# A change to a kernel

A Trainium2 kernel in Tile. Each change is traced through the code before it is run; then its result is given, and at the end why.

## The inputs

From the reference program:

~~~python
D_MODEL = 2048
BATCH = 1
SEQ = 512
DEPTH = 1
HEAD_DIM = 128
N_HEADS_A = D_MODEL // 256
N_KV_A = max(1, N_HEADS_A // 4)
N_HEADS_B = D_MODEL // 256
GRID_W = 64
NA_ROWS = 8
NA_COLS = 16
Q_BLOCK = 128
ROPE_THETA = 10000.0
ROPE_AXIS_DIM = HEAD_DIM // 2
D_FF = -(-(8 * D_MODEL) // (3 * 256)) * 256
NORM_EPS = 1e-6
IN_SPLITS = (
    N_HEADS_A * HEAD_DIM,
    N_KV_A * HEAD_DIM,
    N_KV_A * HEAD_DIM,
    N_HEADS_B * HEAD_DIM,
    N_HEADS_B * HEAD_DIM,
    N_HEADS_B * HEAD_DIM,
    D_MODEL,
    D_MODEL,
)
D_IN = sum(IN_SPLITS)
kernel_name = "hybrid_gqa_natten_gated_encoder_block"
_drawn_inputs = setup_inputs
def setup_inputs(seed: int = 0) -> dict:
    key = jax.random.key(seed)
    ks = jax.random.split(key, 20)
    f32 = jnp.float32
    D = D_MODEL
    def w(k, shape, fan_in):
        return jax.random.normal(k, shape, f32) * (fan_in ** -0.5)
    def gain(k, shape):
        return 1.0 + 0.05 * jax.random.normal(k, shape, f32)
    return {
        "x": jax.random.normal(ks[0], (BATCH, SEQ, D), f32),
        "c": jax.random.normal(ks[1], (BATCH, D), f32),
        "w_ada": w(ks[2], (DEPTH, D, 6 * D), D) * 0.5,
        "b_ada": 0.02 * jax.random.normal(ks[3], (DEPTH, 6 * D), f32),
        "norm1_w": gain(ks[4], (DEPTH, D)),
        "w_in": w(ks[5], (DEPTH, D, D_IN), D),
        "q_norm_w": gain(ks[6], (DEPTH, HEAD_DIM)),
        "k_norm_w": gain(ks[7], (DEPTH, HEAD_DIM)),
        "nat_rpb": 0.1 * jax.random.normal(ks[8], (DEPTH, N_HEADS_B, 2 * NA_ROWS - 1, 2 * NA_COLS - 1), f32),
        "w_oa": w(ks[9], (DEPTH, N_HEADS_A * HEAD_DIM, D), N_HEADS_A * HEAD_DIM),
        "w_ob": w(ks[10], (DEPTH, N_HEADS_B * HEAD_DIM, D), N_HEADS_B * HEAD_DIM),
        "w_out": w(ks[11], (DEPTH, D, D), D),
        "norm2_w": gain(ks[12], (DEPTH, D)),
        "w_ffn_gate": w(ks[13], (DEPTH, D, D_FF), D),
        "w_ffn_up": w(ks[14], (DEPTH, D, D_FF), D),
        "w_ffn_down": w(ks[15], (DEPTH, D_FF, D), D_FF),
        "final_w": gain(ks[16], (D,)),
    }
def setup_inputs(seed=0):
    import zlib
    import numpy as np
    out = dict(_drawn_inputs(seed))
    spreads = {}
    factors = {'b_ada': 3.074,
     'norm1_w': 8.0,
     'q_norm_w': 8.0,
     'k_norm_w': 8.0,
     'nat_rpb': 8.0,
     'norm2_w': 3.782}
    for name, (base, spread) in spreads.items():
        noise = np.random.default_rng([zlib.crc32(name.encode()), seed]).standard_normal(out[name].shape)
        drawn = base * np.exp(spread * noise) if base else spread * noise
        out[name] = __import__('jax').numpy.asarray(drawn.astype(out[name].dtype))
    for name, factor in factors.items():
        out[name] = (out[name] * factor).astype(out[name].dtype)
    return out
~~~

## The kernel

This version passes the check below. Parts that the changes do not touch are left out, as marked.

~~~python
import functools
import itertools
from contextlib import ExitStack
import numpy as np
import concourse.bass as bass
import concourse.tile as tile
from concourse import mybir
from concourse._compat import with_exitstack
from concourse.masks import make_identity
F32 = mybir.dt.float32
F32R = mybir.dt.float32r
AF = mybir.ActivationFunctionType
ALU = mybir.AluOpType
AX = mybir.AxisListType
P = 128
D = 2048
T = 512
NT = T // P
KT = D // P
HD = 128
GRID_W = 64
ROWS = T // GRID_W
WIN = 16
HALF = WIN // 2
DFF = 5632
FT = DFF // P
EPS = 1e-6
SCALE = HD ** -0.5
NEG = -1.0e30
QA, KA, VA, QB, KB, VB, GA, GB = 0, 1024, 1280, 1536, 2560, 3584, 4608, 6656
RPB_R, RPB_C = 2 * ROWS - 1, 2 * WIN - 1
TB_PAD = 240
TB_LEN = 945
TB_RUN = 720
def token_order(a):
    n, d = a.shape
    return np.ascontiguousarray(a.reshape(ROWS, GRID_W, d).transpose(1, 0, 2)).reshape(n, d)
def grid_order(a):
    n, d = a.shape
    return np.ascontiguousarray(a.reshape(GRID_W, ROWS, d).transpose(1, 0, 2)).reshape(n, d)
def rope_tables():
    t = np.arange(T)
    row = (t // GRID_W).astype(np.float32)
    col = (t % GRID_W).astype(np.float32)
    ax = HD // 2
    inv = (np.float32(10000.0) ** (-np.arange(0, ax, 2, dtype=np.float32) / np.float32(ax))).astype(np.float32)
    ang = np.concatenate([row[:, None] * inv[None], col[:, None] * inv[None]], axis=-1).astype(np.float32)
    cos = np.repeat(np.cos(ang).astype(np.float32), 2, axis=1)
    sin = np.repeat(np.sin(ang).astype(np.float32), 2, axis=1)
    sin[:, 0::2] *= -1.0
    both = np.concatenate([token_order(cos), token_order(sin)], axis=1)
    return np.ascontiguousarray(both.reshape(NT, P, 2 * HD).transpose(1, 0, 2)).reshape(P, NT * 2 * HD)
def window_masks():
    def block(i, b0, b1):
        m = np.full((P, (b1 - b0) * P), NEG, np.float32)
        for p in range(P):
            col = i * WIN + p // ROWS
            cs = min(max(col - HALF, 0), GRID_W - WIN)
            for kc in range((i + b0) * WIN, (i + b1) * WIN):
                if cs <= kc < cs + WIN:
                    o = (kc - (i + b0) * WIN) * ROWS
                    m[p, o:o + ROWS] = 0.0
        return m
    return np.concatenate([block(1, -1, 2), block(0, 0, 2), block(NT - 1, -1, 1)], axis=1)
@with_exitstack
def encoder_block(ctx: ExitStack, tc, xp, c, w_mod, w_gmod, b_ada, norm1_w, w_in, q_norm_w, k_norm_w, tb,
                  w_oa, w_ob, w_out, norm2_w, w_gate, w_up, w_down, final_w, rope, wmask, out):
    nc = tc.nc
    V, S, G = nc.vector, nc.scalar, nc.gpsimd
    const = ctx.enter_context(tc.tile_pool(name="const", bufs=1))
    small = ctx.enter_context(tc.tile_pool(name="small", bufs=4))
    ps = ctx.enter_context(tc.tile_pool(name="ps", bufs=1, space=bass.MemoryType.PSUM))
    edge = ctx.enter_context(tc.tile_pool(name="edge", bufs=1, side="right"))
    edge.tile([P, 56], F32, name="edge")
    wp = tc.alloc_tile_pool(name="wp", bufs=3, side="right")
    io = tc.alloc_tile_pool(name="io", bufs=3, side="right")
    wbufs = {"raw": 4, "w": 3, "pad": 0, "at": 0}
    def wtile(tag):
        at = wbufs["at"]
        return wp.tile([P, 1024 + wbufs["pad"]], F32R, tag=tag, name=tag, bufs=wbufs["w"])[:, at:at + 1024]
    dram = ctx.enter_context(tc.tile_pool(name="dram", bufs=1, space=bass.MemoryType.DRAM))
    def bank(tag):
        return ps.tile([P, 512], F32, tag=tag, name=tag, bufs={"mm": 4, "S": 2, "T": 1, "Y": 1}[tag])
    const.tile([P, 88], F32, name="left_edge")
    ident = const.tile([P, P], F32, name="ident")
    make_identity(nc, ident)
    ones = const.tile([P, P], F32, name="ones")
    V.memset(ones, 1.0)
    ones_r = const.tile([P, P], F32R, name="ones_r")
    V.tensor_copy(ones_r, ones)
    def split(hi, lo, src, eng=V):
        ins = S.activation(hi, src, AF.Copy)
        if wbufs.get("pin"):
            tc.keep_in_program_order(ins)
        eng.tensor_sub(lo, src, hi)
    def pair(pool, tag, width, bufs):
        return (pool.tile([P, width], F32R, tag=tag + "h", name=tag + "h", bufs=bufs),
                pool.tile([P, width], F32R, tag=tag + "l", name=tag + "l", bufs=bufs))
    def mm3(o, lh, ll, rh, rl, start, stop, **kw):
        nc.tensor.matmul(o, lh, rh, start=start, stop=False, **kw)
        nc.tensor.matmul(o, lh, rl, start=False, stop=False, **kw)
        nc.tensor.matmul(o, ll, rh, start=False, stop=stop, **kw)
    def unit(w, k0, nk, c0, ncol, buf=()):
        pool, tag, bufs = buf or (wp, "raw", wbufs["raw"])
        raw = pool.tile([P, 1024], F32, tag=tag, name=tag, bufs=bufs)
        r3 = raw[:, :nk * ncol].rearrange("p (k n) -> p k n", k=nk)
        nc.sync.dma_start(r3, w[k0 * P:(k0 + nk) * P, c0:c0 + ncol].rearrange("(k p) n -> p k n", p=P))
        return raw[:, :nk * ncol], r3
    def wsplit(w, k0, nk, c0, ncol, eng=V):
        raw, _ = unit(w, k0, nk, c0, ncol)
        hi, lo = wtile("whi"), wtile("wlo")
        split(hi[:, :nk * ncol], lo[:, :nk * ncol], raw, eng)
        v = lambda t: t[:, :nk * ncol].rearrange("p (k n) -> p k n", k=nk)
        return v(hi), v(lo)
    bg = []
    later = []
    between = []
    def step():
        if between:
            (between.pop(0) or (lambda: None))()
    def pump():
        while later:
            later.pop(0)()
        if bg:
            try:
                next(bg[0])
            except StopIteration:
                bg.pop(0)
                pump()
    def form1(ws, c0, g, xs, banks, evac, eng=V):
        nk = 8 // g
        n = len(xs)
        for k0 in range(0, n, nk):
# ... lines 134 to 143 left out
        for wi, bs in enumerate(banks):
            for j in range(g):
                evac(wi, j, bs[j])
    def form2(w, c0, xs, evac, r0=0, eng=V, tiles=range(NT), tags=("mm",) * NT):
        n = len(xs)
        banks = {i: bank(t) for i, t in zip(tiles, tags)}
        for k0 in range(0, n, 2):
# ... lines 151 to 161 left out
    def rsqrt_mean(ssq, n, width):
        ms = small.tile([P, 24], F32, tag="ms", name="ms")[:, :width]
        r = small.tile([P, 24], F32, tag="rr", name="rr")[:, :width]
        t = small.tile([P, 24], F32, tag="rt", name="rt")[:, :width]
        V.tensor_scalar(ms, ssq, 1.0 / n, EPS, op0=ALU.mult, op1=ALU.add)
        S.activation(t, ms, AF.Sqrt)
        V.reciprocal(r, t)
        V.tensor_mul(t, r, r)
        V.tensor_mul(t, t, ms)
        V.tensor_scalar(t, t, -0.5, 1.5, op0=ALU.mult, op1=ALU.add)
        V.tensor_mul(r, r, t)
        return r
    def square(src, acc):
        junk = io.tile([P, 512], F32, tag="io", name="junk")
        S.activation(junk, src, AF.Square, accum_out=acc)
    def row_rstd(acc):
        ssq = small.tile([P, 1], F32, tag="ssq", name="ssq")
        V.reduce_sum(ssq, acc, axis=AX.X)
        return rsqrt_mean(ssq, D, 1)
    p_h = tc.alloc_tile_pool(name="p_h", bufs=1, side="left")
    p_cb = tc.alloc_tile_pool(name="p_cb", bufs=1, side="left")
    cb = p_cb.tile([P, D], F32, name="cb")
    p_q = tc.alloc_tile_pool(name="p_q", bufs=1, side="left")
    p_x = tc.alloc_tile_pool(name="p_x", bufs=1, side="right")
    vrow = io.tile([P, 512], F32, tag="io", name="vrow")[:112, :P]
    row = lambda ap: ap.rearrange("o (k p) -> (o k) p", p=P)
    crow = p_x.tile([1, D], F32, name="crow")
    nc.scalar.dma_start(crow, c)
    nc.scalar.dma_start(vrow[0:16], row(c))
    nc.scalar.dma_start(vrow[16:32], row(norm1_w))
    nc.scalar.dma_start(vrow[32:48], row(norm2_w))
    nc.scalar.dma_start(vrow[48:80], row(b_ada[:, 0:2 * D]))
    nc.scalar.dma_start(vrow[80:112], row(b_ada[:, 3 * D:5 * D]))
    vps = bank("Y")
    nc.tensor.transpose(vps[:, :112], vrow, ident[:112, :112])
    vec = const.tile([P, 112], F32, name="vec")
    V.tensor_copy(vec, vps[:, :112])
    cact = const.tile([P, KT], F32, name="cact")
    S.activation(cact, vec[:, 0:16], AF.Silu)
    n1, n2 = vec[:, 16:32], vec[:, 32:48]
    b_sh1, b_sc1, b_sh2, b_sc2 = (vec[:, 48 + 16 * i:64 + 16 * i] for i in range(4))
    s1 = const.tile([P, KT], F32, name="s1")
    t1 = const.tile([P, KT], F32, name="t1")
    s2 = const.tile([P, KT], F32, name="s2")
    t2 = const.tile([P, KT], F32, name="t2")
    for b_s in (b_sc1, b_sc2):
        V.tensor_scalar(b_s, b_s, 1.0, None, op0=ALU.add)
    abuf = []
    def gate_sums(g, q, acc):
        G.memset(acc, 0.0)
        col = (2 + 3 * g) * D + q * 512
        nc.sync.dma_start(acc[0:1, :], b_ada[:, col:col + 512])
        for k0 in range(0, KT, 2):
            _, r3 = unit(w_gmod, k0, 2, g * D + q * 512, 512, abuf)
            for e in range(2):
                tc.keep_in_program_order(V.scalar_tensor_tensor(
                    acc, r3[:, e], cact[:, k0 + e:k0 + e + 1], acc, op0=ALU.mult, op1=ALU.add))
            yield
    def gate_row(dst, q, acc, tag):
        hi, lo = (io.tile([P, 512], F32R, tag="io", name="ada_s") for _ in range(2))
        split(hi, lo, acc)
        y = bank(tag)
        nc.tensor.matmul(y, ones_r, hi, start=True, stop=False)
        nc.tensor.matmul(y, ones_r, lo, start=False, stop=True)
        o = io.tile([P, 512], F32, tag="io", name="ada_o")
        S.activation(o[0:1, :], y[0:1, :], AF.Copy)
        nc.sync.dma_start(dst[q], o[0:1, :])
    def gate1(q):
        acc = io.tile([P, 512], F32, tag="acc", name="acc", bufs=2)
        yield from gate_sums(0, q, acc)
        yield
        yield
        gate_row(g1_d, q, acc, "Y")
        yield
    def c_rows(cb, crow):
        for q in range(4):
            b = bank("S")
            nc.tensor.matmul(b, ones[0:1, :], crow[:, q * 512:(q + 1) * 512], start=True, stop=True)
            S.activation(cb[:, q * 512:(q + 1) * 512], b, AF.Silu)
    def ada_mod(m, k, cb, to, pool, tag, bufs):
        s, b_s, nw, t, b_t = to
        y = small.tile([P, 2, 2], F32, tag="mod", name="mod")
        for j in range(2):
            r0 = (2 * m + 1 - j) * D + k * P
            for e in range(2):
                es = slice(e * 1024, (e + 1) * 1024)
                raw = pool.tile([P, 1024], F32, tag=tag, name="araw", bufs=bufs)
                nc.sync.dma_start(raw, w_mod[r0:r0 + P, es])
                tc.keep_in_program_order(V.scalar_tensor_tensor(
                    raw, raw, 1.0, cb[:, es], op0=ALU.mult, op1=ALU.mult, accum_out=y[:, e, j:j + 1]))
                if j == 0 or e == 0:
                    yield
        with tc.high_priority():
            z = small.tile([P, 2], F32, tag="modz", name="modz")
            V.tensor_add(z, y[:, 0], y[:, 1])
            V.scalar_tensor_tensor(s[:, k:k + 1], z[:, 0:1], b_s[:, k:k + 1], nw[:, k:k + 1], op0=ALU.add, op1=ALU.mult)
            V.tensor_add(t[:, k:k + 1], z[:, 1:2], b_t[:, k:k + 1])
        yield
    def rows(dst, src):
        for q in range(4):
            nc.sync.dma_start(dst[:, q * 512:(q + 1) * 512], src[q].partition_broadcast(P).rearrange("p o d -> p (o d)"))
    st = lambda dt: p_q.tile([P, 512], dt, tag="st", name="st", bufs=2 * NT)
    q_acc = [st(F32) for _ in range(NT)]
    rp = p_q.tile([P, NT, 2, HD], F32, name="rp")
    xplace = {(i, q): f"h{8 + 2 * q + i // 2}{'hl'[i % 2]}" for i in range(NT) for q in range(3)}
    xt = [[p_h.tile([P, 512], F32, tag=xplace[i, q], name=f"xt{i}{q}") if q < 3 else
           p_x.tile([P, 512], F32, name=f"xt{i}{q}") for q in range(4)] for i in range(NT)]
    c_rows(cb, crow)
    ssq4 = small.tile([P, NT], F32, tag="ssq4", name="ssq4", bufs=1)
    mv = small.tile([P, NT, 2], F32, tag="mv", name="mv", bufs=1)
    sq = small.tile([P, NT, 2], F32, tag="sq", name="sq", bufs=1)
    for i in range(NT):
        bn = small.tile([P, 2, 6], F32, tag="bn", name="bn")
        for q in (2, 0, 3, 1):
            nc.sync.dma_start(xt[i][q], xp[i * P:(i + 1) * P, q * 512:(q + 1) * 512])
            if q < 2:
                square(xt[i][q], sq[:, i, q:q + 1])
            else:
                V.bn_stats(bn[:, q - 2], xt[i][q])
        V.bn_aggr(mv[:, i], bn)
    V.tensor_mul(ssq4, mv[:, :, 0], mv[:, :, 0])
    V.tensor_add(ssq4, ssq4, mv[:, :, 1])
    V.scalar_tensor_tensor(ssq4, ssq4, 1024.0, sq[:, :, 0], op0=ALU.mult, op1=ALU.add)
    V.tensor_add(ssq4, ssq4, sq[:, :, 1])
    r4 = rsqrt_mean(ssq4, D, NT)
    def scale_x(q):
        for i in range(NT):
            if q == 0 or i % 2:
                S.activation(xt[i][q], xt[i][q], AF.Copy, scale=r4[:, i:i + 1])
            else:
                V.tensor_scalar(xt[i][q], xt[i][q], r4[:, i:i + 1], None, op0=ALU.mult)
    scale_x(0)
    hT = []
    sg_a = [dram.tile([P, T], F32, name=f"sga{j}") for j in range(KT)]
    sg_b = [dram.tile([P, T], F32, name=f"sgb{j}") for j in range(KT)]
    keep = {GA + 512 * n: sg_a[4 * n:4 * n + 4] for n in range(4)}
    accs = {QA: q_acc} | {c0: [p_x.tile([P, T], F32, name=f"acc{c0}_{j}") for j in range(4)] for c0 in keep}
    EARLY, MID, LATE = (0, 1, 2, 4, 8, 12, 16), (0, 2, 4, 8, 12, 16), (0, 4, 8, 12, 16)
    kv_b = [bank("mm") for _ in range(NT)]
    turn = itertools.cycle("SST")
    def ada1(k):
        for _ in ada_mod(0, k, cb, (s1, b_sc1, n1, t1, b_sh1), p_x, "araw", 4):
            pass
    def h_tile(k):
        with tc.high_priority():
            tp = bank("Y")
            for i in range(NT):
                nc.tensor.transpose(tp[:, i * P:(i + 1) * P], xt[i][k // 4][:, k % 4 * P:(k % 4 + 1) * P], ident)
            hf = io.tile([P, T], F32, tag="io", name="hf")
            S.activation(hf, tp, AF.Identity, scale=s1[:, k:k + 1], bias=t1[:, k:k + 1])
            hT.append(pair(p_h, f"h{k}", T, 1))
            split(*hT[k], hf)
    kv = []
    for k in range(KT):
        if k % 2 == 0:
            whi, wlo = wsplit(w_in, k, 2, KA, 512)
        if k == 0:
            ada1(0)
        if k % 4 == 1 and k < 13:
            scale_x(k // 4 + 1)
        h_tile(k)
        if k == 0:
            ada1(1)
        for i in range(NT):
            sl = slice(i * P, (i + 1) * P)
            mm3(kv_b[i], hT[k][0][:, sl], hT[k][1][:, sl], whi[:, k % 2], wlo[:, k % 2], k == 0, k == KT - 1)
# ... lines 328 to 331 left out
        for c0, acc in accs.items():
            ends = {QA: EARLY, GA: MID}.get(c0, LATE)
            if k + 1 not in ends:
                continue
            a0 = ends[ends.index(k + 1) - 1]
            ws = {}
            for k0 in range(a0, k + 1, 2):
                m = min(2, k + 1 - k0)
                hi, lo = wsplit(w_in, k0, m, c0, 512)
                ws.update({k0 + e: (hi[:, e], lo[:, e]) for e in range(m)})
            for i in range(4):
                sl = slice(i * P, (i + 1) * P)
                b = bank(next(turn))
                for kk in range(a0, k + 1):
                    (wh, wl), (hh, hl) = ws[kk], hT[kk]
                    if c0 == QA:
                        mm3(b, hh[:, sl], hl[:, sl], wh, wl, kk == a0, kk == k)
                    else:
                        mm3(b, wh[:, sl], wl[:, sl], hh, hl, kk == a0, kk == k)
                if a0 == 0:
                    S.activation(acc[i], b, AF.Copy)
                else:
                    V.tensor_add(acc[i], acc[i], b)
                if k == KT - 1 and c0 in keep:
                    nc.sync.dma_start(keep[c0][i], acc[i])
        if k + 2 < KT:
            ada1(k + 2)
    p_x.release()
    def keep_gate(dst):
        def evac(w, j, b):
            o = io.tile([P, T], F32, tag="go", name="go", bufs=2)
            V.tensor_copy(o, b)
            nc.sync.dma_start(dst[j], o)
        return evac
    def gates(dst, base, j0, j1, eng=V):
        for j in range(j0, j1, 2):
            form1([w_in], base + j * P, 2, hT, [[bank("mm"), bank("mm")]], keep_gate(dst[j:]), eng)
    p_a = tc.alloc_tile_pool(name="p_a", bufs=1, side="right")
    nc.sync.dma_start(rp, rope.rearrange("p (i s d) -> p i s d", i=NT, s=2))
    nw = {}
    for nm, w in (("q", q_norm_w), ("k", k_norm_w)):
        nw[nm] = p_q.tile([P, HD], F32, name=f"nw{nm}")
        nc.sync.dma_start(nw[nm], w.partition_broadcast(P).rearrange("p o d -> p (o d)"))
    def head_ssq(src, nh, acc):
        for h in range(nh):
            junk = io.tile([P, 512], F32, tag="io", name="junk")[:, :HD]
            S.activation(junk, src[:, h * HD:(h + 1) * HD], AF.Square, accum_out=acc[:, h:h + 1])
    def norm_rope(src, nh, i, r, w, dst):
# ... lines 380 to 382 left out
        a, b, rot = (p_a.tile([P, 512], F32, tag="rt", name="rt", bufs=3) for _ in range(3))
# ... lines 384 to 390 left out
        tp = bank("T")
        for h in range(nh):
            nc.tensor.transpose(tp[:, h * P:(h + 1) * P], a[:, h * HD:(h + 1) * HD], ident)
        hi, lo = (d.rearrange("p (h t) -> p h t", h=nh)[:, :, i * P:(i + 1) * P] for d in dst)
        split(hi, lo, h3(tp))
    kT = pair(p_a, "k", 2 * T, 1)
    def rstds(srcs, nh):
        ssq = small.tile([P, 16], F32, tag="ssq16", name="ssq16")[:, :NT * nh]
        for i, src in enumerate(srcs):
            head_ssq(src, nh, ssq[:, nh * i:nh * i + nh])
        r = rsqrt_mean(ssq, HD, NT * nh)
        return [r[:, nh * i:nh * i + nh] for i in range(NT)]
# ... lines 403 to 409 left out
    q1 = [p_a.tile([P, 512], F32, tag="q1", name="q1", bufs=NT) for _ in range(NT)]
# ... lines 411 to 417 left out
    y_d = [dram.tile([P, T], F32, name=f"y{h}") for h in range(16)]
    def keep_y(h, yb):
        o = io.tile([P, T], F32, tag="y", name="yo", bufs=2)
        S.activation(o, yb, AF.Copy)
        nc.scalar.dma_start(y_d[h], o)
    def softmax(pool, src, scale, w, bufs=2):
        mx = small.tile([P, 1], F32, tag="mx", name="mx")
        V.reduce_max(mx, src, axis=AX.X)
        V.tensor_scalar(mx, mx, -scale, None, op0=ALU.mult)
        e = pool.tile([P, 512], F32, tag="e", name="e", bufs=bufs)[:, :w]
        sm = small.tile([P, 1], F32, tag="sm", name="sm")
        S.activation(e, src, AF.Exp, bias=mx, scale=scale, accum_out=sm)
        rs = small.tile([P, 1], F32, tag="rs", name="rs")
# ... lines 431 to 469 left out
    g1_d = [dram.tile([1, 512], F32, name=f"g1d{q}") for q in range(4)]
    g2_d = [dram.tile([1, 512], F32, name=f"g2d{q}") for q in range(4)]
    p_ar = tc.alloc_tile_pool(name="p_ar", bufs=1, side="right")
# ... lines 473 to 476 left out
    p_b = tc.alloc_tile_pool(name="p_b", bufs=1, side="right")
    msk = p_b.tile([P, 7 * P], F32, name="msk")
    nc.sync.dma_start(msk, wmask)
    KR = [(0, 2), (0, 3), (1, 4), (2, 4)]
    MS = [3 * P, 0, 0, 5 * P]
    def bias_of(h):
        raw = p_b.tile([P, 768], F32, tag="braw", name="braw", bufs=1)[:, :TB_RUN]
# ... lines 484 to 486 left out
        bm = p_b.tile([P, 7 * P], F32, tag="bm", name="bm", bufs=2)
# ... lines 488 to 494 left out
    def att_b(h, q, k, v, vs):
        bm = bias_of(h)
        pt = [t.rearrange("p (k q) -> p k q", k=NT) for t in pair(p_b, "pt", NT * T, 1)]
        for i in range(NT):
# ... lines 499 to 504 left out
            s = p_b.tile([P, 384], F32, tag="sb", name="sb", bufs=2)[:, :w]
# ... lines 506 to 513 left out
        for n, kk in enumerate((1, 2, 0, 3)):
# ... lines 515 to 531 left out
    p_y = tc.alloc_tile_pool(name="p_y", bufs=1, side="right")
    yT = [pair(p_y, f"y{k}", T, 1) for k in range(KT)]
    for h in range(KT):
        yr = p_y.tile([P, T], F32, tag="yr", name="yr", bufs=2)
# ... lines 536 to 540 left out
    gpool = tc.alloc_tile_pool(name="gpool", bufs=1, side="left")
    gate = gpool.tile([P, D], F32, name="gate1")
    p_m = tc.alloc_tile_pool(name="p_m", bufs=1, side="left")
    mT = [pair(p_m, f"m{k}", T, 1) for k in range(KT)]
    def gated(src, dst):
        def evac(w, j, b):
            g = io.tile([P, T], F32, tag="io", name="g")
            nc.sync.dma_start(g, src[j])
            S.activation(g, g, AF.Sigmoid)
            o = p_y.tile([P, T], F32, tag="o", name="o", bufs=4)
            V.tensor_mul(o, g, b)
            dst.append(o)
        return evac
# ... lines 554 to 560 left out
    x2_d = dram.tile([P, NT, D], F32, name="x2d")
    sqp = [small.tile([P, 2, 4], F32, tag=f"sq{n}", name=f"sq{n}", bufs=1) for n in range(2)]
    sq2 = [sqp[i // 2][:, i % 2] for i in range(NT)]
    x2, n3, p_r, p_z = [], [], None, None
    def switch():
# ... lines 566 to 573 left out
        wp = tc.alloc_tile_pool(name="wf", bufs=1, side="right", reuse_waits="tile")
        io = tc.alloc_tile_pool(name="io2", bufs=3, side="right", reuse_waits="tile")
        wbufs.update(raw=5, w=5, pad=64)
        p_z = tc.alloc_tile_pool(name="p_z", bufs=1, side="right", reuse_waits="tile")
        p_r = tc.alloc_tile_pool(name="p_r", bufs=1, side="right", reuse_waits="tile")
        x2.extend(p_r.tile([P, D], F32, tag=f"x{i}", name=f"x{i}") for i in range(NT))
        n3.extend(p_r.tile([P, 512], F32, tag=f"n{i}", name=f"n{i}") for i in range(NT))
    def load_x():
        rows(gate, g1_d)
        for i in range(NT):
            nc.sync.dma_start(x2[i], xp[i * P:(i + 1) * P, :])
    between.extend((None, switch))
    between.extend((load_x,))
    def residual(cc, g, ssq, eng, keep=None):
        cs = slice(cc * 512, (cc + 1) * 512)
        def evac(i, b):
            o = io.tile([P, 512], F32, tag="io", name="ro")
            V.tensor_mul(o, b, g[:, cs])
            eng.tensor_add(x2[i][:, cs], x2[i][:, cs], o)
            if ssq:
                square(x2[i][:, cs], ssq[i][:, cc:cc + 1])
            if keep is not None:
                nc.sync.dma_start(keep[:, i, cs], x2[i][:, cs])
        return evac
    OTHER = ("S", "S", "T", "Y")
    for cc in range(3):
        form2(w_out, cc * 512, mT, residual(cc, gate, sq2, G, x2_d), tags=OTHER if cc % 2 else ("mm",) * NT)
    ORDER = (1, 2, 3, 5, 6, 7, 4)
    HALVES = ((1,), (2, 3), (5, 6), (7, 4)), ((1,), (2, 4), (5, 6), (7, 3))
    BANK = {1: "mm", 2: "mm", 3: "mm", 5: "mm", 6: "S", 7: "S", 4: "Y"}
    def form_pool(name, side):
        return tc.alloc_tile_pool(name=name, bufs=1, side=side, reuse_waits="tile")
    def half(t, n=2):
        return t.rearrange("p (a q n) -> p a q n", q=2, n=256) if n == 2 else t.rearrange("p (q n) -> p q n", q=2)
    def split7(parts, tiles, kinds):
        d = {}
        for (src, views), (hi, lo), rs in zip(parts, tiles, kinds):
            split(hi, lo, src)
            for r, v in zip(rs, views):
                d[r] = (v(hi), v(lo))
        return d
    def wforms(w, k0, c0):
# ... lines 616 to 619 left out
        (_, b11, b12), (r1, b21, b22) = rt
        ta = wp.tile([P, 1024], F32, tag="ta", name="ta", bufs=2)
        tb = wp.tile([P, 1024], F32, tag="tb", name="tb", bufs=1)
        t1, t2_ = (half(ta)[:, a] for a in range(2))
# ... lines 624 to 628 left out
        hl = [[wtile(t) for t in ("whi", "wlo")] for _ in range(4)]
# ... lines 630 to 634 left out
    def group7(wsrc, xs, order, dst):
# ... lines 636 to 648 left out
        with tc.high_priority():
            p1 = io.tile([P, 512], F32, tag="io", name="p1").rearrange("p (c n) -> p c n", c=2)
# ... lines 651 to 658 left out
    SU = KT // 4
    FU = FT // 4
    def raw_tile(name):
        return wp.tile([P, 1024], F32, tag="raw", name=name, bufs=wbufs["raw"])
    turn = itertools.cycle("SST")
    blk = lambda t: t.rearrange("p (q n) -> p q n", q=2)
    hx = {s: {} for s in range(SU)}
    eo = {}
    def h2_half(s, t, e, tiles):
        eo[s, t] = e
        for a in range(2):
# ... lines 670 to 682 left out
        for a, r, (hi, lo) in zip(range(2), ((1, 2), ("21", 4))[t], tiles):
            split(hi, lo, e[:, a * 512:(a + 1) * 512])
            hx[s][r] = (blk(hi), blk(lo))
    def normed(n):
        ssq = small.tile([P, 2], F32, tag="ssq2", name="ssq2")
        V.reduce_sum(ssq, sqp[n], axis=AX.X)
        r = rsqrt_mean(ssq, D, 2)
        for c0, c1 in ((0, 512), (512, 1536), (1536, D)):
# ... lines 691 to 698 left out
    def two(pool, tag):
        return [pool.tile([P, 512], F32R, tag=tag + t, name=tag + t) for t in "hl"]
    def last_group(pr):
        form2(w_out, 3 * 512, mT, lambda i, b: residual(3, gate, sq2, V if i % 2 else G, x2_d)(i, b), tiles=pr,
              tags=("mm", "mm") if pr[0] else ("S", "S"))
        normed(pr[0] // 2)
    def early(s):
        e = p_z.tile([P, 1024], F32, tag="ze", name="ze") if s == 0 else raw_tile("eo")
        h2_half(s, 0, e, [two(p_z, f"z{s}{a}") for a in range(2)])
    last_group((0, 1))
    wu = {}
    def w_units(s):
        wbufs["at"] = 16
        for e in range(2):
            wu[s, e] = wsplit(w_gate, 4 * s + 2 * e, 2, 0, 512)
# ... lines 714 to 719 left out
    xt2 = {(s, n): [f_a.tile([P, 1024], F32R, tag=f"x{s}{n}{t}", name=f"x{s}{n}{t}") for t in "hl"]
           for s in range(SU - 1) for n in (2, 3) if (s, n) != (2, 3)}
    def s_forms(s):
        e0, e1 = eo.pop((s, 0)), eo.pop((s, 1))
        a11, a12, a21, a22 = e0[:, :512], e0[:, 512:], e1[:, :512], e1[:, 512:]
        sa = wp.tile([P, 1024], F32, tag="ta", name="sa", bufs=2)
        sb = wp.tile([P, 1024], F32, tag="tb", name="sb", bufs=1)
# ... lines 727 to 730 left out
        for n, src, rs in ((2, sa, (5, 6)), (3, sb, (7, 3))):
            if (s, n) not in xt2:
                xt2[s, n] = [(f_a if s < SU - 1 else fb[0]).tile([P, 1024], F32R, tag=f"x{s}{n}{t}", name=f"x{s}{n}{t}")
# ... lines 734 to 739 left out
    def classical(s, t, part=(0, 1)):
        for f2 in part:
            for e in range(2):
                hi, lo = wu[s, e]
                xh, xl = hx[s][((1, 2), ("21", 4))[t][e]]
                for q in range(2):
                    for f in (2 * f2, 2 * f2 + 1):
                        fs = slice(f * P, (f + 1) * P)
                        first, last = (s, e, q, t) == (0, 0, 0, 0), (s, e, q) == (SU - 1, 1, 1)
                        mm3(banks[f][:, t * 256:(t + 1) * 256], hi[:, q, fs], lo[:, q, fs], xh[:, q], xl[:, q],
                            first, last, skip_group_check=True)
    def p21(s):
        if s < 2:
            t = f_a.tile([P, 1024], F32R, tag=f"x23{'hl'[s]}", name=f"p21{s}")
            return t[:, :512], t[:, 512:]
        at, wbufs["at"] = wbufs["at"], 0
        t = [wtile(t)[:, :512] for t in ("whi", "wlo")]
        wbufs["at"] = at
        return t
    def second(s):
        b = two(f_a, f"x{s}b") if s < SU - 1 else fb[1]
        h2_half(s, 1, raw_tile("eo"), [p21(s), b])
    def both(s):
        h2_half(s, 0, raw_tile("eo"), [two(f_a, f"x{s}{a}") for a in range(2)])
        if s == SU - 1:
            t = p_z.tile([P, 1024], F32R, tag="ze", name="z3")
            fb[1] = t[:, :512], t[:, 512:]
        second(s)
# ... lines 768 to 789 left out
    ff_d = [dram.tile([P, 2048], F32, name=f"ffd{n}") for n in range(FU)]
    c_p = form_pool("c", "right")
    def c_tile():
        c = c_p.tile([P, 2048], F32, tag="c", name="c", bufs=3)
        return c, c.rearrange("p (a t q n) -> p a t q n", a=2, t=2, q=2)
    pair0 = []
    def first_pair(s):
        if s == SU - 1:
            wbufs["at"] = 0
            raw = raw_tile("ffr")
            nc.sync.dma_start(raw, ff_d[0][:, :1024])
            pair0.extend((wtile("whi"), wtile("wlo")))
            split(*pair0, raw)
    def gated_out(n, cs):
        for a in range(2):
            sl = slice(a * 1024, (a + 1) * 1024)
            V.tensor_mul(cs[1][:, sl], cs[1][:, sl], cs[0][:, sl])
        nc.sync.dma_start(ff_d[n], cs[1])
# ... lines 808 to 831 left out
    def end_gate():
# ... lines 833 to 838 left out
        x2 = [p_c.tile([P, D], F32, name=f"xr{i}") for i in range(NT)]
        g2 = p_c.tile([P, D], F32, name="g2")
        p_fl = form_pool("p_fl", "left")
        abuf[:] = [wp, "ta", 2]
        acc = wp.tile([P, 1024], F32, tag="tb", name="acc2", bufs=1)
# ... lines 844 to 846 left out
    def gate2(q):
        gate_row(g2_d, q, acc2[q], "mm")
        nc.sync.dma_start(g2[:, q * 512:(q + 1) * 512], g2_d[q].partition_broadcast(P).rearrange("p o d -> p (o d)"))
    def merge(c, i):
        cs = slice(c * 1024, (c + 1) * 1024)
        t = wp.tile([P, 1024], F32, tag="ta", name="xs", bufs=2)
        nc.sync.dma_start(t, x2_d[:, i, cs])
        V.tensor_mul(x2[i][:, cs], x2[i][:, cs], g2[:, cs])
        V.tensor_add(x2[i][:, cs], x2[i][:, cs], t)
    class Tokens:
        def __init__(self, t):
            self.t = t
        def __getitem__(self, ix):
            t, c = divmod(ix[1].start // P, 2)
            return self.t[:, t, c * P:(c + 1) * P]
    class FF:
        def __init__(self, u0, n):
            self.u0, self.n, self.pairs = u0, n, {}
        def __len__(self):
            return 4 * self.n
        def pair(self, j):
            if j not in self.pairs and j == self.u0 == 0:
                self.pairs[0] = pair0
            if j not in self.pairs:
                n, a = divmod(j, 2)
                raw = raw_tile("ffr")
                nc.sync.dma_start(raw, ff_d[self.u0 + n][:, a * 1024:(a + 1) * 1024])
                pool, tag = (p_f, f"f{j}") if j < 9 and self.n > 1 else (p_fl, f"l{j}")
                hl = [pool.tile([P, 1024], F32R, tag=tag + t, name=tag + t) for t in "hl"]
                split(*hl, raw)
                self.pairs[j] = hl
            return self.pairs[j]
        def __getitem__(self, k):
            j, q = divmod(k, 2)
            return tuple(Tokens(half(t)[:, :, q]) for t in self.pair(j))
    f0 = 40
    wl = {}
    fw = []
    def last_w(j):
        cc, k = divmod(j, 2)
        raw, _ = unit(w_down, f0 + 2 * k, 2, cc * 512, 512)
        wl[cc, k] = [p_f.tile([P, 1024], F32R, tag=f"f{j}{t}", name=f"lw{j}{t}") for t in "hl"]
        split(*wl[cc, k], raw)
    def load_fw():
        for j, t in enumerate("hl"):
            w = p_f.tile([P, 1024], F32, tag=f"f8{t}", name=f"fw{j}")
            nc.sync.dma_start(w, final_w[j * 1024:(j + 1) * 1024].partition_broadcast(P))
            fw.append(w)
    def pin(on):
        wbufs["pin"] = on
    chunks = [FF(0, 5), FF(5, 5), FF(10, 1)]
# ... lines 898 to 915 left out
    sq3 = [small.tile([P, 4], F32, tag=f"sq3{i}", name=f"sq3{i}", bufs=1) for i in range(NT)]
    for i in range(NT):
        sl = slice(i * P, (i + 1) * P)
# ... lines 919 to 941 left out
def kernel(x, c, w_ada, b_ada, norm1_w, w_in, q_norm_w, k_norm_w, nat_rpb, w_oa, w_ob, w_out, norm2_w,
# ... lines 943 to 948 left out
    tb = np.zeros((nh, ROWS, TB_LEN), nat_rpb.dtype)
    for r in range(ROWS):
        tb[:, r, TB_PAD - 7 + r:TB_PAD - 7 + r + RPB_R * RPB_C] = flat
    tb = tb.reshape(nh * ROWS, TB_LEN)
    sh1, sc1, gm1, sh2, sc2, gm2 = np.split(np.asarray(w_ada[0]), 6, axis=1)
    arrays = {
        "xp": token_order(np.asarray(x)[0]), "c": f(c), "w_mod": f(np.concatenate([m.T for m in (sh1, sc1, sh2, sc2)])), "w_gmod": f(np.concatenate([gm1, gm2], axis=1)),
        "b_ada": f(b_ada),
        "norm1_w": f(norm1_w), "w_in": f(w_in[0]), "q_norm_w": f(q_norm_w), "k_norm_w": f(k_norm_w), "tb": tb,
        "w_oa": f(w_oa[0]), "w_ob": f(w_ob[0]), "w_out": f(w_out[0]), "norm2_w": f(norm2_w),
# ... lines 959 to 962 left out
    aps = {n: nc.dram_tensor(f"in_{n}", a.shape, mybir.dt.from_np(a.dtype), kind="ExternalInput").ap()
           for n, a in arrays.items()}
    out = nc.dram_tensor("out_0", (T, D), F32, kind="ExternalOutput").ap()
# ... lines 966 to 970 left out
~~~

## The check

Each version is built for the chip and then run in the instruction-level simulator with its race detector on. The run must end, and the outputs must be finite and agree with the reference within bounds. A version can fail by a data race, a semaphore race, a deadlock, NaN or inf, wrong values, a read of memory that it has not written, or a refusal by the build. The simulator fills memory that was never written with NaN and refuses most reads of bytes that still belong to an earlier tile. Tile gives a tile its slot at its first write; tiles of one tag take their slots in the order in which the code first writes them, while other ready work may be reordered; a deadlock over slots is found when the kernel is built.

## Change 1, to the kernel above

~~~diff
--- before.py
+++ after.py
@@ -63,8 +63,8 @@
         return m
     return np.concatenate([block(1, -1, 2), block(0, 0, 2), block(NT - 1, -1, 1)], axis=1)
 @with_exitstack
-def encoder_block(ctx: ExitStack, tc, xp, c, w_mod, w_gmod, b_ada, norm1_w, w_in, q_norm_w, k_norm_w, tb,
-                  w_oa, w_ob, w_out, norm2_w, w_gate, w_up, w_down, final_w, rope, wmask, out):
+def encoder_block(ctx: ExitStack, tc, xp, c, vrows, w_mod, w_gmod, b_ada, w_in, q_norm_w, k_norm_w, tb,
+                  w_oa, w_ob, w_out, w_gate, w_up, w_down, final_w, rope, wmask, out):
     nc = tc.nc
     V, S, G = nc.vector, nc.scalar, nc.gpsimd
     const = ctx.enter_context(tc.tile_pool(name="const", bufs=1))
@@ -112,6 +112,8 @@
         split(hi[:, :nk * ncol], lo[:, :nk * ncol], raw, eng)
         v = lambda t: t[:, :nk * ncol].rearrange("p (k n) -> p k n", k=nk)
         return v(hi), v(lo)
+    def raw_tile(name):
+        return wp.tile([P, 1024], F32, tag="raw", name=name, bufs=wbufs["raw"])
     bg = []
     later = []
     between = []
@@ -159,12 +161,14 @@
             pump()
         for i in tiles:
             evac(i, banks[i])
-    def rsqrt_mean(ssq, n, width):
+    def rsqrt_mean(ssq, n, width, beside=None):
         ms = small.tile([P, 24], F32, tag="ms", name="ms")[:, :width]
         r = small.tile([P, 24], F32, tag="rr", name="rr")[:, :width]
         t = small.tile([P, 24], F32, tag="rt", name="rt")[:, :width]
         V.tensor_scalar(ms, ssq, 1.0 / n, EPS, op0=ALU.mult, op1=ALU.add)
         S.activation(t, ms, AF.Sqrt)
+        if beside:
+            beside()
         V.reciprocal(r, t)
         V.tensor_mul(t, r, r)
         V.tensor_mul(t, t, ms)
@@ -173,7 +177,7 @@
         return r
     def square(src, acc):
         junk = io.tile([P, 512], F32, tag="io", name="junk")
-        S.activation(junk, src, AF.Square, accum_out=acc)
+        return S.activation(junk, src, AF.Square, accum_out=acc)
     def row_rstd(acc):
         ssq = small.tile([P, 1], F32, tag="ssq", name="ssq")
         V.reduce_sum(ssq, acc, axis=AX.X)
@@ -183,21 +187,34 @@
     cb = p_cb.tile([P, D], F32, name="cb")
     p_q = tc.alloc_tile_pool(name="p_q", bufs=1, side="left")
     p_x = tc.alloc_tile_pool(name="p_x", bufs=1, side="right")
+    pin = tc.keep_in_program_order
+    st = lambda dt: p_q.tile([P, 512], dt, tag="st", name="st", bufs=2 * NT)
+    q_acc = [st(F32) for _ in range(NT)]
+    rp = p_q.tile([P, NT, 2, HD], F32, name="rp")
+    def h_pair(k, dt=F32R):
+        return p_h.tile([P, 1024], dt, tag=f"h{k}", name=f"h{k}" if dt == F32R else f"xt{k}")
+    xt = [[h_pair(8 + i, F32), p_x.tile([P, 1024], F32, name=f"xu{i}")] for i in range(NT)]
+    x_of = lambda i, q: xt[i][q // 2][:, q % 2 * 512:(q % 2 + 1) * 512]
+    for i in range(NT):
+        for e in (1, 0):
+            pin(nc.sync.dma_start(xt[i][e], xp[i * P:(i + 1) * P, e * 1024:(e + 1) * 1024]))
     vrow = io.tile([P, 512], F32, tag="io", name="vrow")[:112, :P]
-    row = lambda ap: ap.rearrange("o (k p) -> (o k) p", p=P)
-    crow = p_x.tile([1, D], F32, name="crow")
-    nc.scalar.dma_start(crow, c)
-    nc.scalar.dma_start(vrow[0:16], row(c))
-    nc.scalar.dma_start(vrow[16:32], row(norm1_w))
-    nc.scalar.dma_start(vrow[32:48], row(norm2_w))
-    nc.scalar.dma_start(vrow[48:80], row(b_ada[:, 0:2 * D]))
-    nc.scalar.dma_start(vrow[80:112], row(b_ada[:, 3 * D:5 * D]))
+    nc.scalar.dma_start(cb[0:1, :], c)
+    nc.scalar.dma_start(vrow, vrows)
+    warm = small.tile([P, 2], F32, tag="ssq", name="warm")
+    pin(S.activation(warm[:, 0:1], ones[:, 0:1], AF.Silu))
+    for q in range(4):
+        b = bank("mm")
+        qs = slice(q * 512, (q + 1) * 512)
+        nc.tensor.matmul(b, ones[0:1, :], cb[0:1, qs], start=True, stop=True)
+        pin(S.activation(cb[:, qs], b, AF.Silu))
     vps = bank("Y")
-    nc.tensor.transpose(vps[:, :112], vrow, ident[:112, :112])
+    pin(nc.tensor.transpose(vps[:, :112], vrow, ident[:112, :112]))
     vec = const.tile([P, 112], F32, name="vec")
     V.tensor_copy(vec, vps[:, :112])
     cact = const.tile([P, KT], F32, name="cact")
-    S.activation(cact, vec[:, 0:16], AF.Silu)
+    pin(S.activation(cact, vec[:, 0:16], AF.Silu))
+    pin(S.activation(warm[:, 1:2], ones[:, 0:1], AF.Sqrt))
     n1, n2 = vec[:, 16:32], vec[:, 32:48]
     b_sh1, b_sc1, b_sh2, b_sc2 = (vec[:, 48 + 16 * i:64 + 16 * i] for i in range(4))
     s1 = const.tile([P, KT], F32, name="s1")
@@ -233,12 +250,7 @@
         yield
         gate_row(g1_d, q, acc, "Y")
         yield
-    def c_rows(cb, crow):
-        for q in range(4):
-            b = bank("S")
-            nc.tensor.matmul(b, ones[0:1, :], crow[:, q * 512:(q + 1) * 512], start=True, stop=True)
-            S.activation(cb[:, q * 512:(q + 1) * 512], b, AF.Silu)
-    def ada_mod(m, k, cb, to, pool, tag, bufs):
+    def ada_mod(m, k, cb, to, pool, tag, bufs, mine=lambda ins: ins):
         s, b_s, nw, t, b_t = to
         y = small.tile([P, 2, 2], F32, tag="mod", name="mod")
         for j in range(2):
@@ -246,7 +258,7 @@
             for e in range(2):
                 es = slice(e * 1024, (e + 1) * 1024)
                 raw = pool.tile([P, 1024], F32, tag=tag, name="araw", bufs=bufs)
-                nc.sync.dma_start(raw, w_mod[r0:r0 + P, es])
+                mine(nc.sync.dma_start(raw, w_mod[r0:r0 + P, es]))
                 tc.keep_in_program_order(V.scalar_tensor_tensor(
                     raw, raw, 1.0, cb[:, es], op0=ALU.mult, op1=ALU.mult, accum_out=y[:, e, j:j + 1]))
                 if j == 0 or e == 0:
@@ -260,102 +272,145 @@
     def rows(dst, src):
         for q in range(4):
             nc.sync.dma_start(dst[:, q * 512:(q + 1) * 512], src[q].partition_broadcast(P).rearrange("p o d -> p (o d)"))
-    st = lambda dt: p_q.tile([P, 512], dt, tag="st", name="st", bufs=2 * NT)
-    q_acc = [st(F32) for _ in range(NT)]
-    rp = p_q.tile([P, NT, 2, HD], F32, name="rp")
-    xplace = {(i, q): f"h{8 + 2 * q + i // 2}{'hl'[i % 2]}" for i in range(NT) for q in range(3)}
-    xt = [[p_h.tile([P, 512], F32, tag=xplace[i, q], name=f"xt{i}{q}") if q < 3 else
-           p_x.tile([P, 512], F32, name=f"xt{i}{q}") for q in range(4)] for i in range(NT)]
-    c_rows(cb, crow)
     ssq4 = small.tile([P, NT], F32, tag="ssq4", name="ssq4", bufs=1)
-    mv = small.tile([P, NT, 2], F32, tag="mv", name="mv", bufs=1)
-    sq = small.tile([P, NT, 2], F32, tag="sq", name="sq", bufs=1)
+    mv = small.tile([P, NT - 1, 2], F32, tag="mv", name="mv", bufs=1)
+    sq = small.tile([P, NT + 1], F32, tag="sq", name="sq", bufs=1)
+    def square2(i, e, acc):
+        pin(S.activation(rp.rearrange("p i s d -> p (i s d)"), xt[i][e], AF.Square, accum_out=acc))
     for i in range(NT):
-        bn = small.tile([P, 2, 6], F32, tag="bn", name="bn")
-        for q in (2, 0, 3, 1):
-            nc.sync.dma_start(xt[i][q], xp[i * P:(i + 1) * P, q * 512:(q + 1) * 512])
-            if q < 2:
-                square(xt[i][q], sq[:, i, q:q + 1])
-            else:
-                V.bn_stats(bn[:, q - 2], xt[i][q])
-        V.bn_aggr(mv[:, i], bn)
-    V.tensor_mul(ssq4, mv[:, :, 0], mv[:, :, 0])
-    V.tensor_add(ssq4, ssq4, mv[:, :, 1])
-    V.scalar_tensor_tensor(ssq4, ssq4, 1024.0, sq[:, :, 0], op0=ALU.mult, op1=ALU.add)
-    V.tensor_add(ssq4, ssq4, sq[:, :, 1])
-    r4 = rsqrt_mean(ssq4, D, NT)
+        if i < NT - 1:
+            bn = small.tile([P, 2, 6], F32, tag="bn", name="bn")
+            for q in range(2):
+                pin(V.bn_stats(bn[:, q], x_of(i, 2 + q)))
+            V.bn_aggr(mv[:, i], bn)
+        else:
+            V.tensor_mul(ssq4[:, :i], mv[:, :, 0], mv[:, :, 0])
+            V.tensor_add(ssq4[:, :i], ssq4[:, :i], mv[:, :, 1])
+            square2(i, 1, ssq4[:, i:i + 1])
+        square2(i, 0, sq[:, i:i + 1])
+    V.scalar_tensor_tensor(ssq4[:, :NT - 1], ssq4[:, :NT - 1], 1024.0, sq[:, :NT - 1], op0=ALU.mult, op1=ALU.add)
+    V.tensor_add(ssq4[:, NT - 1:], ssq4[:, NT - 1:], sq[:, NT - 1:NT])
+    mods = itertools.chain.from_iterable(
+        ada_mod(0, k, cb, (s1, b_sc1, n1, t1, b_sh1), p_x, "araw", 4, pin if k == 0 else lambda ins: ins)
+        for k in range(KT))
+    def ada1(n):
+        for _ in range(n):
+            next(mods, None)
+    r4 = rsqrt_mean(ssq4, D, NT, lambda: ada1(1))
     def scale_x(q):
         for i in range(NT):
+            x, r = x_of(i, q), r4[:, i:i + 1]
             if q == 0 or i % 2:
-                S.activation(xt[i][q], xt[i][q], AF.Copy, scale=r4[:, i:i + 1])
+                pin(S.activation(x, x, AF.Copy, scale=r))
             else:
-                V.tensor_scalar(xt[i][q], xt[i][q], r4[:, i:i + 1], None, op0=ALU.mult)
+                pin(V.tensor_scalar(x, x, r, None, op0=ALU.mult))
     scale_x(0)
+    ada1(3)
     hT = []
     sg_a = [dram.tile([P, T], F32, name=f"sga{j}") for j in range(KT)]
     sg_b = [dram.tile([P, T], F32, name=f"sgb{j}") for j in range(KT)]
     keep = {GA + 512 * n: sg_a[4 * n:4 * n + 4] for n in range(4)}
     accs = {QA: q_acc} | {c0: [p_x.tile([P, T], F32, name=f"acc{c0}_{j}") for j in range(4)] for c0 in keep}
-    EARLY, MID, LATE = (0, 1, 2, 4, 8, 12, 16), (0, 2, 4, 8, 12, 16), (0, 4, 8, 12, 16)
     kv_b = [bank("mm") for _ in range(NT)]
     turn = itertools.cycle("SST")
-    def ada1(k):
-        for _ in ada_mod(0, k, cb, (s1, b_sc1, n1, t1, b_sh1), p_x, "araw", 4):
-            pass
     def h_tile(k):
-        with tc.high_priority():
-            tp = bank("Y")
-            for i in range(NT):
-                nc.tensor.transpose(tp[:, i * P:(i + 1) * P], xt[i][k // 4][:, k % 4 * P:(k % 4 + 1) * P], ident)
-            hf = io.tile([P, T], F32, tag="io", name="hf")
-            S.activation(hf, tp, AF.Identity, scale=s1[:, k:k + 1], bias=t1[:, k:k + 1])
-            hT.append(pair(p_h, f"h{k}", T, 1))
-            split(*hT[k], hf)
-    kv = []
-    for k in range(KT):
-        if k % 2 == 0:
-            whi, wlo = wsplit(w_in, k, 2, KA, 512)
-        if k == 0:
-            ada1(0)
-        if k % 4 == 1 and k < 13:
-            scale_x(k // 4 + 1)
-        h_tile(k)
-        if k == 0:
-            ada1(1)
+        tp = bank("Y")
+        for i in range(NT):
+            pin(nc.tensor.transpose(tp[:, i * P:(i + 1) * P], x_of(i, k // 4)[:, k % 4 * P:(k % 4 + 1) * P], ident))
+        h = h_pair(k)
+        hT.append((h[:, :T], h[:, T:]))
+        at = dict(scale=s1[:, k:k + 1], bias=t1[:, k:k + 1])
+        S.activation(h[:, :T], tp, AF.Identity, **at)
+        hf = io.tile([P, T], F32, tag="io", name="hf")
+        S.activation(hf, tp, AF.Identity, **at)
+        V.tensor_sub(h[:, T:], hf, h[:, :T])
+    kv, wkv = [], {}
+    def kv_w(k, n):
+        hi, lo = wsplit(w_in, k, n, KA, 512)
+        wkv.update({k + e: (hi[:, e], lo[:, e]) for e in range(n)})
+    def kv_mm(k):
         for i in range(NT):
             sl = slice(i * P, (i + 1) * P)
-            mm3(kv_b[i], hT[k][0][:, sl], hT[k][1][:, sl], whi[:, k % 2], wlo[:, k % 2], k == 0, k == KT - 1)
+            mm3(kv_b[i], hT[k][0][:, sl], hT[k][1][:, sl], *wkv[k], k == 0, k == KT - 1)
         if k == KT - 1:
             for i in range(NT):
                 kv.append(st(F32))
                 S.activation(kv[i], kv_b[i], AF.Copy)
-        for c0, acc in accs.items():
-            ends = {QA: EARLY, GA: MID}.get(c0, LATE)
-            if k + 1 not in ends:
-                continue
-            a0 = ends[ends.index(k + 1) - 1]
-            ws = {}
-            for k0 in range(a0, k + 1, 2):
-                m = min(2, k + 1 - k0)
-                hi, lo = wsplit(w_in, k0, m, c0, 512)
-                ws.update({k0 + e: (hi[:, e], lo[:, e]) for e in range(m)})
-            for i in range(4):
-                sl = slice(i * P, (i + 1) * P)
-                b = bank(next(turn))
-                for kk in range(a0, k + 1):
-                    (wh, wl), (hh, hl) = ws[kk], hT[kk]
-                    if c0 == QA:
-                        mm3(b, hh[:, sl], hl[:, sl], wh, wl, kk == a0, kk == k)
+    def block(c0, b, i, ws, ks, a0, k):
+        sl = slice(i * P, (i + 1) * P)
+        for kk in ks:
+            (wh, wl), (hh, hl) = ws[kk], hT[kk]
+            if c0 == QA:
+                mm3(b, hh[:, sl], hl[:, sl], wh, wl, kk == a0, kk == k)
+            else:
+                mm3(b, wh[:, sl], wl[:, sl], hh, hl, kk == a0, kk == k)
+    def group_w(c0, a0, k):
+        ws = {}
+        for k0 in range(a0, k + 1, 2):
+            m = min(2, k + 1 - k0)
+            hi, lo = wsplit(w_in, k0, m, c0, 512)
+            ws.update({k0 + e: (hi[:, e], lo[:, e]) for e in range(m)})
+        return ws
+    kq = raw_tile("kq")
+    pin(nc.sync.dma_start(kq.rearrange("p (e n) -> p e n", e=2),
+                          w_in[0:P, 0:2 * KA].rearrange("p (e n) -> p e n", e=2)[:, :, 0:512]))
+    kqw = [wtile(t) for t in ("whi", "wlo")]
+    split(*kqw, kq)
+    wq, wkv[0] = ([t[:, e * 512:(e + 1) * 512] for t in kqw] for e in range(2))
+    h_tile(0)
+    A, B = (QA, GA), (GA + 512, GA + 1024, GA + 1536)
+    stages = (
+        ((0,), ((A, 0, 0),), {2: 1, 4: 1, 6: 1, 7: 1}, {5: 1}),
+        ((1,), ((B, 0, 1),), {n: 1 for n in range(2, 12)}, {7: 2, 11: 3}),
+        ((2,), ((A, 1, 2),), {n: 1 for n in (1, 3, 5, 7)}, {4: 4}),
+        ((3,), ((B, 2, 3),), {n: 1 for n in (1, 3, 5, 7, 9, 11)}, {4: 5, 10: 6}),
+        ((4, 5), ((A, 3, 5),), {n: 1 for n in (1, 2, 4, 5, 6, 8)}, {7: 7}),
+        ((6, 7), ((B, 4, 7),), {n: 1 for n in range(1, 13)}, {4: 8, 9: 9}),
+        ((8, 9), ((A, 6, 9),), {n: 1 for n in range(1, 9)}, {3: 10, 7: 11}),
+        ((10, 11), ((B, 8, 11),), {n: 1 for n in range(1, 11)}, {4: 12, 9: 13}),
+        ((12, 13), ((A, 10, 13),), {}, {2: 14, 5: 15}),
+        ((14, 15), ((A, 14, 15), (B, 12, 15)), {}, {}),
+    )
+    scales = {(1, 1): 1, (3, 12): 2, (6, 4): 3}
+    for m, (ks, work, sums, tiles) in enumerate(stages):
+        ahead = []
+        if m == 1:
+            c0, a0, k = B[0], 0, 1
+            ws = group_w(c0, a0, k)
+            for i in range(3):
+                ahead.append(bank(next(turn)))
+                block(c0, ahead[i], i, ws, (0,), a0, k)
+        for k in ks:
+            if k % 2:
+                kv_w(k, min(2, KT - k))
+            kv_mm(k)
+        n = 0
+        for groups, a0, k in work:
+            for c0 in groups:
+                if m == 0:
+                    ws = {0: wq} if c0 == QA else group_w(c0, a0, k)
+                elif not (ahead and n == 0):
+                    ws = group_w(c0, a0, k)
+                for i in range(4):
+                    if n < len(ahead):
+                        b = ahead[n]
+                        block(c0, b, i, ws, (1,), a0, k)
                     else:
-                        mm3(b, wh[:, sl], wl[:, sl], hh, hl, kk == a0, kk == k)
-                if a0 == 0:
-                    S.activation(acc[i], b, AF.Copy)
-                else:
-                    V.tensor_add(acc[i], acc[i], b)
-                if k == KT - 1 and c0 in keep:
-                    nc.sync.dma_start(keep[c0][i], acc[i])
-        if k + 2 < KT:
-            ada1(k + 2)
+                        b = bank(next(turn))
+                        block(c0, b, i, ws, range(a0, k + 1), a0, k)
+                    acc = accs[c0][i]
+                    if a0 == 0:
+                        pin(S.activation(acc, b, AF.Copy))
+                    else:
+                        V.tensor_add(acc, acc, b)
+                    if k == KT - 1 and c0 in keep:
+                        nc.sync.dma_start(keep[c0][i], acc)
+                    n += 1
+                    ada1(sums.get(n, 0))
+                    if (m, n) in scales:
+                        scale_x(scales[m, n])
+                    if n in tiles:
+                        h_tile(tiles[n])
     p_x.release()
     def keep_gate(dst):
         def evac(w, j, b):
@@ -658,8 +713,6 @@
             V.tensor_sub(d21, d21, p[4])
     SU = KT // 4
     FU = FT // 4
-    def raw_tile(name):
-        return wp.tile([P, 1024], F32, tag="raw", name=name, bufs=wbufs["raw"])
     turn = itertools.cycle("SST")
     blk = lambda t: t.rearrange("p (q n) -> p q n", q=2)
     hx = {s: {} for s in range(SU)}
@@ -951,11 +1004,13 @@
         tb[:, r, TB_PAD - 7 + r:TB_PAD - 7 + r + RPB_R * RPB_C] = flat
     tb = tb.reshape(nh * ROWS, TB_LEN)
     sh1, sc1, gm1, sh2, sc2, gm2 = np.split(np.asarray(w_ada[0]), 6, axis=1)
+    b = np.asarray(b_ada)
+    vrows = np.concatenate([np.asarray(a).reshape(-1, P) for a in (c, norm1_w, norm2_w, b[:, 0:2 * D], b[:, 3 * D:5 * D])])
     arrays = {
-        "xp": token_order(np.asarray(x)[0]), "c": f(c), "w_mod": f(np.concatenate([m.T for m in (sh1, sc1, sh2, sc2)])), "w_gmod": f(np.concatenate([gm1, gm2], axis=1)),
+        "xp": token_order(np.asarray(x)[0]), "c": f(c), "vrows": vrows, "w_mod": f(np.concatenate([m.T for m in (sh1, sc1, sh2, sc2)])), "w_gmod": f(np.concatenate([gm1, gm2], axis=1)),
         "b_ada": f(b_ada),
-        "norm1_w": f(norm1_w), "w_in": f(w_in[0]), "q_norm_w": f(q_norm_w), "k_norm_w": f(k_norm_w), "tb": tb,
-        "w_oa": f(w_oa[0]), "w_ob": f(w_ob[0]), "w_out": f(w_out[0]), "norm2_w": f(norm2_w),
+        "w_in": f(w_in[0]), "q_norm_w": f(q_norm_w), "k_norm_w": f(k_norm_w), "tb": tb,
+        "w_oa": f(w_oa[0]), "w_ob": f(w_ob[0]), "w_out": f(w_out[0]),
         "w_gate": f(w_ffn_gate[0]), "w_up": f(w_ffn_up[0]), "w_down": f(w_ffn_down[0]), "final_w": f(final_w),
         "rope": rope_tables(), "wmask": window_masks(),
     }
~~~

### Trace

1. The hunks in order.
- Signature: `vrows` comes in, `norm1_w` and `norm2_w` go out.
- `raw_tile` moves up (tag "raw").
- `rsqrt_mean` gains `beside`. `square` returns its instruction.
- Prologue: x loads are pinned first. `xt` becomes four [P,1024] tiles under tags h8..h11 plus four `xu` in `p_x`. c goes to `cb[0:1]`, with four "mm" banks, `warm` (tag "ssq") and one vrow DMA.
- `ada_mod` gains `mine`, and `c_rows` is removed.
- Statistics: `mv` has 3 rows, `sq` is [P,5], and `rp` serves as junk.
- `mods` and `ada1(n)` step a shared generator.
- `h_tile`: single h{k} tile of 1024, two Identity activations.
- The main loop becomes a `stages` table with banks S/S/T by `turn`, four "mm" banks for kv, and whi/wlo tiles.
- Host: `vrows`.

2. Operand order. If `arrays` is passed by position, it runs xp, c, vrows, w_mod, w_gmod, b_ada, w_in, q_norm_w, k_norm_w, tb, w_oa, w_ob, w_out, w_gate, w_up, w_down, final_w, rope, wmask. The new signature has the same order. The call itself is left out. `vrows` has 16+16+16+32+32 = 112 rows of 128, matching `vrow[:112, :P]` and the old row positions.

3. Does the later `def pin(on)` break `pin = tc.keep_in_program_order`? Both bind one local. The callers `scale_x`, `h_tile`, `square2` and the `mods` expression all run before the later `def`, so the name still holds the scheduling call at each use.

4. Space in `p_x`. Before: crow 8 KiB, four x tiles of 2 KiB = 8, araw 16, acc 32, total 64 KiB. After: xu 16, araw 16, acc 32, total 64 KiB. `p_h`: 16 tags of 4 KiB against 32 of 2 KiB, equal. No growth.

5. c row. The DMA writes `cb[0:1, :]`, the matmul reads `ones[0:1, :]` and `cb[0:1, qs]`, and Silu then writes `cb[:, qs]` from PSUM. The write over row 0 follows the matmul's read of the same tile and is a tracked dependency. The four "mm" banks are finished before `kv_b` is first written in `kv_mm(0)`. Every partition of cb is written before `ada_mod` reads it.

6. Statistics. For i = 0..2, bn covers columns 1024..2047, giving mean and variance. `ssq4*1024 + sq` adds the squares of the first half. For i = 3, `square2(i, 1, ssq4[:, 3:4])` and `sq[:, 3:4]` give the two halves, and the final add joins them. `sq[:, 4]` is never read. `rp` flattened is 4*2*128 = 1024 columns, equal to the source width, and its real load comes later into the same tile.

7. Reuse of h8..h11. `x_of(i, k // 4)` uses `xt[i][0]` for k = 0..7. Pair 8 is first written in `h_tile(8)` in stage 5, after `h_tile(7)` in stage 4. All accessors of the old tile come earlier, so no cycle forms.

8. Weight slots, three per tag. Stage 3 writes the kv tile for k = 3,4, then three B tiles, while the kv tile is still wanted by `kv_mm(4)` in stage 4. Can the third B tile get a slot? Slots come from a free pool, so it can take the one freed by the first B group, whose readers are earlier. Stage 4 holds kv(5,6) plus two tiles for `range(3, 6, 2)`, three in all. Stage 5 has kv(7,8) plus two. The held count never passes three.

9. Banks in stage 1. Stage 0 draws eight from `turn`, so the `ahead` banks are T, S, S, three banks against T:1 and S:2. The fourth draw, T, follows evacuation of `ahead[0]`. Each ahead block starts with kk == 0 and stops with kk == 1 in its own bank. Closed.

10. How many steps of `mods` write one column of `s1`? In `ada_mod` the `yield` under `if j == 0 or e == 0` fires at (0,0), (0,1) and (1,0). At (1,1) nothing yields, and the code goes on to `V.scalar_tensor_tensor(s[:, k:k + 1], ...)` and `V.tensor_add(t[:, k:k + 1], ...)`, then the last `yield`. So four `next` calls complete one k, and `h_tile(k)` needs 4(k+1) calls before it. The sums total agrees: 4 before the stages, then 4+10+4+6+6+12+8+10 = 60, altogether 64 = 16*4.

11. `h_tile(0)`: `rsqrt_mean(..., lambda: ada1(1))` gives 1 and `ada1(3)` gives 3, total 4, and 4 are needed. `s1[:, 0:1]` and `t1[:, 0:1]` are written. Good.

12. `h_tile(1)`: stage 0 is `{2: 1, 4: 1, 6: 1, 7: 1}, {5: 1}`. The work is A = (QA, GA), so n runs 1..8. n=2: call 5, k=1 at (0,0). n=4: call 6, k=1 at (0,1). n=5: no sum, then `if n in tiles: h_tile(tiles[n])` runs `h_tile(1)`. Total is 6 where 8 are needed. Calls 7 and 8 come at n=6 and n=7, later in the code.

13. Does anything else write column 1 of s1 or t1 earlier? `s1 = const.tile([P, KT], ...)` has no memset, and the only writer before this point is `ada_mod`, for k=0. `h_tile(1)` reads `scale=s1[:, k:k + 1], bias=t1[:, k:k + 1]` with k=1 in both activations. Dependencies follow code order, so the write at call 8 is ordered after this read, not before it. No schedule supplies the value.

14. The remaining tiles. h2: stage 1, n=7, 8+6 = 14, needs 12. h3: 18, needs 16. h4: 20, needs 20. h5: 24, needs 24. h6: stage 3, n=10, 22+5 = 27, needs 28, and the final step comes at n=11, so this is a second unwritten column. h7: 33, needs 32. h8: 38, needs 36. h9: 43, needs 40. h10: 49, needs 44. h11: 53, needs 48. h12: 58, needs 52. h13: 63, needs 56. h14 and h15: 64, enough.

15. Scales: `scale_x(1)` runs at stage 1 n=1, before h4. Part 2 runs at stage 3 n=12, before h8. Part 3 runs at stage 6 n=4, before h12. These are in time.

16. Weighing. Slots, banks, space and statistics close. The certain fault is the pair of activations in `h_tile(1)` taking per-partition scale and bias from columns of `s1` and `t1` that nothing has written. The bytes hold the NaN fill, which would spread through hT[1] to every projection. The cause met first is the read of unwritten memory, on every schedule. `h_tile(6)` repeats it. The forecast is a failure by an unwritten read, with a NaN report as the near alternative.

Verdict before the run: it reads memory that it has not written, or goes out of bounds (chance of passing: 5 in 100).

### Result

The version read memory that it had not written, or went out of bounds.

~~~text
RuntimeError: Attempt to read data for sbuf tensor t1_145 (id: 28) accessed memory that's uninitialized
~~~

## Trying a fix

Steps 12 and 13 name it: the message's `t1_145` fits the `t1` tile, read as `bias` by `h_tile(1)` after 6 of the 8 calls. `h_tile(6)` in step 14 has the same slip, 27 of 28. Both tiles must follow their final sums.

~~~diff
--- before.py
+++ after.py
@@ -361,8 +361,8 @@
     A, B = (QA, GA), (GA + 512, GA + 1024, GA + 1536)
     stages = (
-        ((0,), ((A, 0, 0),), {2: 1, 4: 1, 6: 1, 7: 1}, {5: 1}),
+        ((0,), ((A, 0, 0),), {2: 1, 4: 1, 6: 1, 7: 1}, {7: 1}),
         ((1,), ((B, 0, 1),), {n: 1 for n in range(2, 12)}, {7: 2, 11: 3}),
         ((2,), ((A, 1, 2),), {n: 1 for n in (1, 3, 5, 7)}, {4: 4}),
-        ((3,), ((B, 2, 3),), {n: 1 for n in (1, 3, 5, 7, 9, 11)}, {4: 5, 10: 6}),
+        ((3,), ((B, 2, 3),), {n: 1 for n in (1, 3, 5, 7, 9, 11)}, {4: 5, 11: 6}),
         ((4, 5), ((A, 3, 5),), {n: 1 for n in (1, 2, 4, 5, 6, 8)}, {7: 7}),
         ((6, 7), ((B, 4, 7),), {n: 1 for n in range(1, 13)}, {4: 8, 9: 9}),
~~~

`ada1` runs before the tile test at the same `n`, so tile 1 follows call 8 and tile 6 follows call 28. Their first readers are in stages 1 and 5, still later. Every other tile has enough calls, and no slot or byte is added. The remaining risk is a second fault hidden by the first, perhaps in left-out lines. Chance of passing: 88 in 100.

The patched version passed the check.

The run confirms that the patched version passes; it was not run on a chip. The patch cures the fault: both tiles now follow the writes of their columns. The two changed lines were run together, so the one for `h_tile(6)` is not proven alone. It gives up only the earlier places of two tiles. Moving the sums instead, to 1, 2, 4, 5 in stage 0 and from 11 to 10 in stage 3, would by the count keep those places; that was not run.

## Why change 1 failed

The rule that decides the case is the check's: an activation's read of its scale or bias from SBUF that nothing has written is refused. Dependencies follow code order, so a write placed later in the code cannot supply an earlier read. Before the change, `ada1(k)` ran a whole `ada_mod` generator in its `for` loop, and each column was finished before its `h_tile(k)`. By the code, a chip would apply leftover SBUF bytes as scale and bias and give wrong activations (not run).

The trace in hindsight. The forecast was right, and by the real cause. Step 12 decided it, resting on step 10's four calls per column. Recounts agree with steps 10 and 14: 4 + 60 = 64 calls, h4 at 20, h5 at 24, h7 at 33. The result settles that an unwritten column is read; the message gives no column, and column 1 is likely, being first in code order. The second fault, `h_tile(6)` in step 14, rests on the count alone, since no run stopped at it. Step 2 rested on the left-out call of the kernel, and step 8 assumed how a freed slot is taken; the patched version's pass supports both.

To carry over. When a change meters a generator through a schedule table, count the `next` calls that one product needs and compare the running total, in code order, at every consumer; a correct grand total proves nothing about the early consumers.
